# Neighbourhood attention on column bands: split query halves, scores on a band, narrow bias tile, zero-filled probabilities

A Trainium2 kernel in Tile, reviewed for correctness before it was run.

## The reference

~~~python
import math
import jax, jax.numpy as jnp
from jax import lax
import numpy as np
D_MODEL = 2048
BATCH = 1
SEQ = 256
DEPTH = 1
DEC_BATCH = 1
DEC_SEQ = 256
PAST_LEN = 128
GRID_W = 64
HEAD_DIM = 128
NA_HEADS = 8
DN_HEADS = 8
NA_WIDTH = NA_HEADS * HEAD_DIM
DN_WIDTH = DN_HEADS * HEAD_DIM
MIX_WIDTH = NA_WIDTH + DN_WIDTH
NA_ROWS_MAX = 8
NA_COLS = 16
CONV_K = 5
CHUNK = 64
D_FF = -(-8 * D_MODEL // (3 * 256)) * 256
RMS_EPS = 1e-6
L2_EPS = 1e-6
OFF_NA = 0
OFF_DN = OFF_NA + 3 * NA_WIDTH
OFF_Z = OFF_DN + 3 * DN_WIDTH
OFF_B = OFF_Z + DN_WIDTH
OFF_A = OFF_B + 2 * DN_HEADS
IN_COLS = OFF_A + 2 * DN_HEADS
kernel_name = "hybrid_na_gdn_encoder"
def rmsnorm(x, w):
    x32 = x.astype(jnp.float32)
    y = x32 * lax.rsqrt(jnp.mean(x32 * x32, axis=-1, keepdims=True) + RMS_EPS)
    return (y * w.astype(jnp.float32)).astype(x.dtype)
def l2norm(x):
    return x * lax.rsqrt(jnp.sum(x * x, axis=-1, keepdims=True) + L2_EPS)
def neighbourhood_attention(q, k, v, rpb):
    B, L, H, d = q.shape
    rows = L // GRID_W
    kr = min(NA_ROWS_MAX, rows)
    grid = lambda t: t.reshape(B, rows, GRID_W, H, d)
    qg, kg, vg = grid(q * (d ** -0.5)), grid(k), grid(v)
    cols = jnp.arange(GRID_W)
    col_start = jnp.clip(cols - NA_COLS // 2, 0, GRID_W - NA_COLS)
    col_idx = col_start[:, None] + jnp.arange(NA_COLS)[None, :]
    dc_idx = col_idx - cols[:, None] + (NA_COLS - 1)
    def row_block(r):
        rs = jnp.clip(r - kr // 2, 0, rows - kr)
        q_r = lax.dynamic_index_in_dim(qg, r, axis=1, keepdims=False)
        k_band = lax.dynamic_slice_in_dim(kg, rs, kr, axis=1)
        v_band = lax.dynamic_slice_in_dim(vg, rs, kr, axis=1)
        k_win = k_band[:, :, col_idx]
        v_win = v_band[:, :, col_idx]
        dr_idx = rs + jnp.arange(kr) - r + (NA_ROWS_MAX - 1)
        bias = rpb[:, dr_idx[None, :, None], dc_idx[:, None, :]]
        s = jnp.einsum('bchd,brcwhd->bhcrw', q_r, k_win).astype(jnp.float32) + bias.astype(jnp.float32)
        p = jax.nn.softmax(s.reshape(B, H, GRID_W, kr * NA_COLS), axis=-1)
        p = p.reshape(s.shape).astype(v.dtype)
        return jnp.einsum('bhcrw,brcwhd->bchd', p, v_win)
    out = lax.map(row_block, jnp.arange(rows))
    return out.transpose(1, 0, 2, 3, 4).reshape(B, L, H * d)
def centred_depthwise_conv(x, w):
    C = x.shape[-1]
    return lax.conv_general_dilated(
        x, w[:, None, :].astype(x.dtype), window_strides=(1,),
        padding=[(CONV_K // 2, CONV_K // 2)],
        dimension_numbers=('NWC', 'WIO', 'NWC'), feature_group_count=C)
def chunk_gated_delta_rule(q, k, v, g, beta):
    B, L, H, dk = q.shape
    n = L // CHUNK
    chunks = lambda t: t.reshape(B, n, CHUNK, H, -1).transpose(0, 3, 1, 2, 4)
    q = chunks(q * (dk ** -0.5))
    k, v = chunks(k), chunks(v)
    g = jnp.cumsum(g.reshape(B, n, CHUNK, H).transpose(0, 3, 1, 2), axis=-1)
    beta = beta.reshape(B, n, CHUNK, H).transpose(0, 3, 1, 2)
    tri = jnp.tril(jnp.ones((CHUNK, CHUNK), dtype=bool))
    strict = jnp.tril(jnp.ones((CHUNK, CHUNK), dtype=bool), k=-1)
    diff = g[..., :, None] - g[..., None, :]
    decay = jnp.where(tri, jnp.exp(jnp.where(tri, diff, 0.0)), 0.0)
    k_beta = k * beta[..., None]
    v_beta = v * beta[..., None]
    a_mat = jnp.where(strict, jnp.einsum('bhncd,bhnsd->bhncs', k_beta, k) * decay, 0.0)
    eye = jnp.eye(CHUNK, dtype=jnp.float32)
    t_mat = lax.linalg.triangular_solve(eye + a_mat, jnp.broadcast_to(eye, a_mat.shape),
                                        left_side=True, lower=True, unit_diagonal=True)
    u = jnp.einsum('bhncs,bhnse->bhnce', t_mat, v_beta)
    w = jnp.einsum('bhncs,bhnsd->bhncd', t_mat, k_beta * jnp.exp(g)[..., None])
    qk = jnp.where(tri, jnp.einsum('bhncd,bhnsd->bhncs', q, k) * decay, 0.0)
    def step(S, inp):
        q_i, k_i, u_i, w_i, g_i, qk_i = inp
        v_new = u_i - jnp.einsum('bhcd,bhde->bhce', w_i, S)
        o = jnp.einsum('bhcd,bhde->bhce', q_i * jnp.exp(g_i)[..., None], S) \
            + jnp.einsum('bhcs,bhse->bhce', qk_i, v_new)
        g_last = g_i[..., -1]
        S = S * jnp.exp(g_last)[..., None, None] + jnp.einsum(
            'bhcd,bhce->bhde', k_i * jnp.exp(g_last[..., None] - g_i)[..., None], v_new)
        return S, o
    to_scan = lambda t: jnp.moveaxis(t, 2, 0)
    xs = (to_scan(q), to_scan(k), to_scan(u), to_scan(w), to_scan(g), to_scan(qk))
    S0 = jnp.zeros((B, H, dk, v.shape[-1]), jnp.float32)
    _, o = lax.scan(step, S0, xs)
    return o.transpose(1, 0, 3, 2, 4).reshape(B, L, H, -1)
def gated_deltanet_bidir(qkv, z, b, a, conv_w, A_log, dt_bias, norm_w):
    B, L, _ = qkv.shape
    qkv = jax.nn.silu(centred_depthwise_conv(qkv, conv_w).astype(jnp.float32))
    q, k, v = jnp.split(qkv, 3, axis=-1)
    heads = lambda t: t.reshape(B, L, DN_HEADS, HEAD_DIM)
    q, k, v = l2norm(heads(q)), l2norm(heads(k)), heads(v)
    beta = jax.nn.sigmoid(b.astype(jnp.float32)).reshape(B, L, 2, DN_HEADS)
    g = -jnp.exp(A_log.astype(jnp.float32)) * jax.nn.softplus(
        a.astype(jnp.float32).reshape(B, L, 2, DN_HEADS) + dt_bias.astype(jnp.float32))
    flip = lambda t: jnp.flip(t, axis=1)
    o_fwd = chunk_gated_delta_rule(q, k, v, g[:, :, 0], beta[:, :, 0])
    o_bwd = flip(chunk_gated_delta_rule(flip(q), flip(k), flip(v), flip(g[:, :, 1]), flip(beta[:, :, 1])))
    o = o_fwd + o_bwd
    o = o * lax.rsqrt(jnp.mean(o * o, axis=-1, keepdims=True) + RMS_EPS) * norm_w.astype(jnp.float32)
    o = o * jax.nn.silu(heads(z).astype(jnp.float32))
    return o.reshape(B, L, DN_WIDTH)
def encoder_layer(h, norm_mix_w, w_in, na_rpb, dn_conv_w, dn_A_log, dn_dt_bias, dn_norm_w,
                  w_out, norm_ffn_w, w_gate, w_up, w_down):
    B, L, _ = h.shape
    xn = rmsnorm(h, norm_mix_w)
    proj = xn @ w_in
    na = lambda i: proj[..., OFF_NA + i * NA_WIDTH: OFF_NA + (i + 1) * NA_WIDTH].reshape(
        B, L, NA_HEADS, HEAD_DIM)
    y_na = neighbourhood_attention(na(0), na(1), na(2), na_rpb)
    y_dn = gated_deltanet_bidir(proj[..., OFF_DN:OFF_Z], proj[..., OFF_Z:OFF_B],
                                proj[..., OFF_B:OFF_A], proj[..., OFF_A:IN_COLS],
                                dn_conv_w, dn_A_log, dn_dt_bias, dn_norm_w)
    mixed = jnp.concatenate([y_na, y_dn.astype(h.dtype)], axis=-1) @ w_out
    h = h + mixed
    hn = rmsnorm(h, norm_ffn_w)
    return h + (jax.nn.silu(hn @ w_gate) * (hn @ w_up)) @ w_down
def trunk(x, norm_mix_w, w_in, na_rpb, dn_conv_w, dn_A_log, dn_dt_bias, dn_norm_w,
          w_out, norm_ffn_w, w_gate, w_up, w_down, final_norm_w):
    h = x
    for i in range(DEPTH):
        h = encoder_layer(h, norm_mix_w[i], w_in[i], na_rpb[i], dn_conv_w[i], dn_A_log[i],
                          dn_dt_bias[i], dn_norm_w[i], w_out[i], norm_ffn_w[i],
                          w_gate[i], w_up[i], w_down[i])
    return rmsnorm(h, final_norm_w)
def setup_inputs(seed: int = 0) -> dict:
    key = jax.random.key(seed)
    ks = jax.random.split(key, 16)
    f32 = jnp.float32
    nrm = lambda k, shape, fan_in: jax.random.normal(k, shape, f32) * (fan_in ** -0.5)
    gain = lambda k, shape: 1.0 + 0.02 * jax.random.normal(k, shape, f32)
    dt = jnp.exp(jax.random.uniform(ks[7], (DEPTH, 2, DN_HEADS), f32,
                                    math.log(1e-3), math.log(1e-1)))
    return {
        "x_prompt": jax.random.normal(ks[0], (BATCH, SEQ, D_MODEL), f32),
        "x_sample": jax.random.normal(ks[1], (DEC_BATCH, DEC_SEQ, D_MODEL), f32),
        "norm_mix_w": gain(ks[2], (DEPTH, D_MODEL)),
        "w_in": nrm(ks[3], (DEPTH, D_MODEL, IN_COLS), D_MODEL),
        "na_rpb": 0.02 * jax.random.normal(ks[4], (DEPTH, NA_HEADS, 2 * NA_ROWS_MAX - 1, 2 * NA_COLS - 1), f32),
        "dn_conv_w": nrm(ks[5], (DEPTH, CONV_K, 3 * DN_WIDTH), CONV_K),
        "dn_A_log": jnp.log(jax.random.uniform(ks[6], (DEPTH, 2, DN_HEADS), f32, 1.0, 16.0)),
        "dn_dt_bias": dt + jnp.log(-jnp.expm1(-dt)),
        "dn_norm_w": gain(ks[8], (DEPTH, HEAD_DIM)),
        "w_out": nrm(ks[9], (DEPTH, MIX_WIDTH, D_MODEL), MIX_WIDTH),
        "norm_ffn_w": gain(ks[10], (DEPTH, D_MODEL)),
        "w_gate": nrm(ks[11], (DEPTH, D_MODEL, D_FF), D_MODEL),
        "w_up": nrm(ks[12], (DEPTH, D_MODEL, D_FF), D_MODEL),
        "w_down": nrm(ks[13], (DEPTH, D_FF, D_MODEL), D_FF),
        "final_norm_w": gain(ks[14], (D_MODEL,)),
    }
def reference(x_prompt, x_sample, norm_mix_w, w_in, na_rpb, dn_conv_w, dn_A_log, dn_dt_bias,
              dn_norm_w, w_out, norm_ffn_w, w_gate, w_up, w_down, final_norm_w):
    y_prompt = trunk(x_prompt, norm_mix_w, w_in, na_rpb, dn_conv_w, dn_A_log, dn_dt_bias,
                     dn_norm_w, w_out, norm_ffn_w, w_gate, w_up, w_down, final_norm_w)
    y_sample = trunk(x_sample, norm_mix_w, w_in, na_rpb, dn_conv_w, dn_A_log, dn_dt_bias,
                     dn_norm_w, w_out, norm_ffn_w, w_gate, w_up, w_down, final_norm_w)
    return (y_prompt, y_sample)
_drawn_inputs = setup_inputs
def setup_inputs(seed=0):
    import zlib
    import numpy as np
    out = dict(_drawn_inputs(seed))
    spreads = {}
    factors = {'norm_mix_w': 3.866,
     'na_rpb': 45.881,
     'dn_norm_w': 6.195,
     'norm_ffn_w': 11.796,
     'final_norm_w': 7.759}
    for name, (base, spread) in spreads.items():
        noise = np.random.default_rng([zlib.crc32(name.encode()), seed]).standard_normal(out[name].shape)
        drawn = base * np.exp(spread * noise) if base else spread * noise
        out[name] = __import__('jax').numpy.asarray(drawn.astype(out[name].dtype))
    for name, factor in factors.items():
        out[name] = (out[name] * factor).astype(out[name].dtype)
    return out
~~~

## The kernel before

This version passed the check below.

Parts that the change does not touch are left out, as marked.

~~~python
from contextlib import ExitStack
import concourse.bass as bass
import concourse.tile as tile
from concourse import mybir
from concourse.masks import make_identity
from concourse._compat import with_exitstack
F32 = mybir.dt.float32
F32R = mybir.dt.float32r
BF16 = mybir.dt.bfloat16
I32 = mybir.dt.int32
AF = mybir.ActivationFunctionType
ALU = mybir.AluOpType
AX = mybir.AxisListType
PSUM = bass.MemoryType.PSUM
DRAM = bass.MemoryType.DRAM
P = 128
T = 512
D = 2048
KT = D // P
H = 8
NB = 2
L = 256
C = 64
FF = 5632
NFF = FF // P
SEG = 4
NSEG = NFF // SEG
NPAIR = NFF // 2
GROUP = 7
NGROUP = 2
SEG0 = NGROUP * GROUP // 2
FIRST_SEG, MID_SEG, LAST_SEGS = 9, 7, (8, 10)
EPS = 1e-6
QSCALE = 128 ** -0.5
BLK = 16
AHEAD = 120
NA_START = 5
NA_GAP = 13
PV_GAP = 5
KQ_START = 20
KQ_GAP = 8
CORE_START = 2
S_GAP = 3
R_GAP = 2
LANE_START = 4
EARLY = 3
N_GAP = 2
FIN_GAP = 5
LANE_WORK = 1800
WARM = 56
DECAY_HEAD = 2
DECAY_ROWS = 11
def r32(ap):
    return ap.bitcast(F32)
@with_exitstack
def hybrid_encoder(ctx: ExitStack, tc: tile.TileContext, xT, w_in, w_ba, w_out, w_gate,
                   w_up, w_down, w_group, nw_mix, nw_ffn, nw_fin, na_bias, conv_w, lane_par,
                   dn_nw, y):
    nc = tc.nc
    act = nc.scalar.activation
    tt = nc.vector.tensor_tensor
    ts = nc.vector.tensor_scalar
    stt = nc.vector.scalar_tensor_tensor
    pin = tc.keep_in_program_order
    def mm(*a, **k):
        pin(nc.tensor.matmul(*a, **k))
    def transpose(*a):
        pin(nc.tensor.transpose(*a))
    cons = ctx.enter_context(tc.tile_pool(name="cons", bufs=1, side="left"))
    wp = ctx.enter_context(tc.tile_pool(name="wp", bufs=2, side="left"))
    cp_cm = tc.tile_pool(name="cp", bufs=1, side="right")
    cp = cp_cm.__enter__()
    xp_cm = tc.tile_pool(name="xp", bufs=1, side="left")
    xp = xp_cm.__enter__()
    dp = ctx.enter_context(tc.tile_pool(name="dp", bufs=1, space=DRAM))
    pg = ctx.enter_context(tc.tile_pool(name="pg", bufs=3, space=PSUM))
    ones = cons.tile([P, P], F32, name="ones")
    nc.vector.memset(ones, 1.0)
    ones_r = cons.tile([P, 1], F32R, name="ones_r")
    act(out=ones_r, in_=ones[:, :1], func=AF.Copy)
    ident = cons.tile([P, P], F32, name="ident")
    make_identity(nc, ident)
    epsc = cons.tile([P, 1], F32, name="epsc")
    nc.vector.memset(epsc, EPS)
    nwm = cons.tile([P, KT], F32, name="nwm")
    nc.sync.dma_start(nwm, nw_mix)
    nwf = cons.tile([P, KT], F32, name="nwf")
    nc.gpsimd.dma_start(nwf, nw_ffn)
    nwl = cons.tile([P, KT], F32, name="nwl")
    nc.gpsimd.dma_start(nwl, nw_fin)
    cw = cons.tile([P, 24, 5], F32, name="cw")
    nc.gpsimd.dma_start(cw, conv_w)
    lpar = cons.tile([P, 2], F32, name="lpar")
    nc.gpsimd.dma_start(lpar, lane_par)
    dnw = cons.tile([P, 1], F32, name="dnw")
    nc.gpsimd.dma_start(dnw, dn_nw)
    s_ba = dp.tile([4, 32, T], F32, name="s_ba")
    s_qq = dp.tile([4, H, NB, C], F32, name="s_qq")
    s_kq = dp.tile([H, P, 2, T], F32, name="s_kq")
    s_gram = dp.tile([4, H * NB, C, 2, C], F32, name="s_gram")
    s_uq = dp.tile([H * NB, 2, C, 4, 2, C], F32, name="s_uq")
    s_na = dp.tile([H, P, T], F32, name="s_na")
    s_h1 = dp.tile([KT, P, T], F32, name="s_h1")
    s_h2 = dp.tile([KT, P, T], F32, name="s_h2")
    s_act = dp.tile([NPAIR, P, 2 * T], F32, name="s_act")
    def split(hi, lo, src, scale=None):
        if scale is None:
            act(out=hi, in_=src, func=AF.Copy)
            tt(lo, src, r32(hi), ALU.subtract)
        else:
            act(out=hi, in_=src, func=AF.Copy, scale=scale)
            stt(lo, src, scale, r32(hi), ALU.mult, ALU.subtract)
    def load_w(src, shape):
        raw = wp.tile([P] + shape, F32, tag="raw", bufs=3, name="w_raw")
        nc.sync.dma_start(raw, src)
        hi = wp.tile([P] + shape, F32R, tag="hi", bufs=3, name="w_hi")
        lo = wp.tile([P] + shape, F32R, tag="lo", bufs=3, name="w_lo")
        with tc.high_priority(offset=AHEAD):
            split(hi, lo, raw)
        return hi, lo
    def mm3(ps, wh, wl, xh, xl, start, stop):
        mm(ps, wh, xh, start=start, stop=False)
        mm(ps, wh, xl, start=False, stop=False)
        mm(ps, wl, xh, start=False, stop=stop)
    def newton_rsqrt(out, x, pool):
        a = pool.tile(list(x.shape), F32, tag="nw", bufs=2, name="nw")
# ... lines 127 to 129 left out
        for _ in range(3):
            stt(a, out, -0.5, x, ALU.mult, ALU.mult)
            tt(a, a, out, ALU.mult)
            stt(out, a, 1.5, out, ALU.add, ALU.mult)
    chains = []
    side = []
    vector_work = []
    def advance(queue):
        while queue:
            try:
                next(queue[0])
                return
            except StopIteration:
                queue.pop(0)
# ... lines 144 to 165 left out
    def col_tile(src, xs):
        ps = pg.tile([P, T], F32, tag="g", name="ps_g")
        half_gemm(ps, src[0], xs[:8], True, False)
        half_gemm(ps, src[1], xs[8:], False, True)
        return ps
    def rstd_bcast(ssq_ps, out, pool, bufs=2, tag="sq"):
        sd = pool.tile([P, T], F32, tag=tag, bufs=bufs, name="sd")
        act(out=sd, in_=ssq_ps, func=AF.Sqrt, scale=1.0 / D, bias=epsc)
        for i in range(0, T, P):
            nc.vector.reciprocal(out[:, i:i + P], sd[:, i:i + P])
    xhi = [xp.tile([P, 8, T], F32R, tag=f"x{i}", name=f"xhi{i}") for i in range(2)]
    xlo = [xp.tile([P, 8, T], F32R, tag=f"x{i + 2}", name=f"xlo{i}") for i in range(2)]
    xs = [(xhi[k // 8][:, k % 8], xlo[k // 8][:, k % 8]) for k in range(KT)]
    wk_cm = tc.tile_pool(name="wk", bufs=1, side="left", reuse_waits="tile")
    wk = wk_cm.__enter__()
    psm = ctx.enter_context(tc.tile_pool(name="psm", bufs=3, space=PSUM))
    pso = ctx.enter_context(tc.tile_pool(name="pso", bufs=1, space=PSUM))
    def sm_tile():
        return psm.tile([P, T], F32, tag="s", name="ps_s")
    kkq = cp.tile([P, C, 2, C], F32, tag="c", name="kkq")
    rstd = wk.tile([P, T], F32, tag="rstd", name="rstd")
    ini_cm = tc.tile_pool(name="ini", bufs=1, side="right", reuse_waits="tile")
    ini = ini_cm.__enter__()
    xr = [ini.tile([P, 2, T], F32, tag=f"xr{j}", name="x_raw") for j in range(8)]
    ba_raw = wp.tile([P, KT, 32], F32, tag="raw", bufs=3, name="ba_raw")
    baw = ini.tile([P, KT, 32], F32, tag="baw", name="ba_w")
    k0w = []
    def split_x(j):
        for i in range(2):
            k = 2 * j + i
            x, w = xr[j][:, i], nwm[:, k:k + 1]
            pin(act(out=xs[k][0], in_=x, func=AF.Copy, scale=w))
            stt(xs[k][1], x, w, r32(xs[k][0]), ALU.mult, ALU.subtract)
    ps = sm_tile()
# ... lines 200 to 202 left out
    def load_k0(i, k):
        if k == 0:
            k0w.append((wp.tile([P, 8, P], F32R, tag="hi", bufs=3, name="w_hi"),
                        wp.tile([P, 8, P], F32R, tag="lo", bufs=3, name="w_lo"),
                        wp.tile([P, 8, P], F32, tag="raw", bufs=3, name="w_raw")))
# ... lines 208 to 228 left out
    def token_rstd():
        acc = ini.tile([P, T], F32, tag="acc", name="ssq_acc")
        for k in range(KT):
            sq = acc if k == 0 else ini.tile([P, T], F32, tag="sq", bufs=2, name="x_sq")
# ... lines 233 to 239 left out
    def evac(ps, tag, bufs=1, pool=None):
        t = (pool or wk).tile([P, T], F32, tag=tag, bufs=bufs, name="ev_" + tag)
        pin(tt(t, ps, rstd, ALU.mult))
        return t
    ps_ba = pso.tile([P, T], F32, tag="o0", name="ps_ba")
# ... lines 245 to 249 left out
    ps_k0 = pg.tile([P, T], F32, tag="g", name="ps_g")
# ... lines 251 to 256 left out
    ps_k1 = pg.tile([P, T], F32, tag="g", name="ps_g")
    half_gemm(ps_k1, w_in[2, 0], xs[:8], True, False)
    token_rstd()
    ba = wk.tile([P, T], F32, tag="xi", bufs=2, name="ba")
    tt(ba, ps_ba, rstd, ALU.mult)
    nc.gpsimd.dma_start(s_ba.rearrange("g r t -> (g r) t"), ba)
    POS = ((0, 3), (1, 2))
    half = (slice(0, 64), slice(64, 128))
    def ranged(ap, pp):
        a = ap.rearrange("p (b c t) -> p b c t", b=NB, c=4)
        return a[:, :, 0:4:3] if pp == 0 else a[:, :, 1:3]
    def conv_silu(ps, ct, out):
        xi = evac(ps, "xi", 2)
        ac = wk.tile([P, T], F32, tag="cacc", bufs=1, name="cacc")
# ... lines 271 to 281 left out
    na_cm = tc.tile_pool(name="na", bufs=1, side="right", reuse_waits="tile")
    na = na_cm.__enter__()
    def kq_post(h, kq, sqh, sql):
# ... lines 285 to 298 left out
        for b, gv in enumerate(grams):
            gs = na.tile([P, 2, 2, C], F32, tag=("kT", "vT")[b], name="gs")
# ... lines 301 to 305 left out
        qrow = na.tile([32, T], F32, tag="vn", name="qrow")
# ... lines 307 to 313 left out
    ln_cm = tc.tile_pool(name="ln", bufs=1, side="right", reuse_waits="tile")
    ln = ln_cm.__enter__()
    tab = wk.tile([P, 3, 4, 16], F32, tag="scs", name="tab")
    scs, egk, egq = tab[:, 0], tab[:, 1], tab[:, 2]
    rqs = wk.tile([P, 2, 16], F32, tag="rqs", name="rqs")
    egl = wk.tile([P, P], F32, tag="egl", name="egl")
    def vec(nm, w=C):
        return ln.tile([P, w], F32, tag=nm, name=nm)
    gt = {}
    def gates():
# ... lines 324 to 355 left out
        G, NG = vec("G"), vec("NG")
        nc.vector.tensor_tensor_scan(G[half[0]], on[half[0]], g[half[0]], 0.0, ALU.mult, ALU.add)
        nc.vector.tensor_tensor_scan(G[half[1], ::-1], on[half[1]], g[half[1], ::-1], 0.0,
                                     ALU.mult, ALU.add)
        ts(NG, G, -1.0, None, ALU.mult)
        tot = vec("tot", 1)
        nc.vector.tensor_copy(tot[half[0]], G[half[0], C - 1:C])
        nc.vector.tensor_copy(tot[half[1]], G[half[1], 0:1])
        beta = vec("beta")
        act(out=beta, in_=bl, func=AF.Exp, scale=-1.0)
        ts(beta, beta, 1.0, None, ALU.add)
        nc.vector.reciprocal(beta, beta)
        kd, eg, el = vec("kd", 2 * C), vec("eg"), vec("el", 1)
        act(out=kd[:, :C], in_=G, func=AF.Exp, scale=-1.0, bias=tot)
        act(out=eg, in_=G, func=AF.Exp)
        act(out=el, in_=tot, func=AF.Exp)
        nc.vector.tensor_copy(kd[:, C:], kd[:, :C])
        dg = vec("dg", P)
        ts(dg, ident, el, None, ALU.mult)
        E = ln.tile([P, C, C], F32, tag="E", name="E")
        nc.gpsimd.memset(E, 0.0)
        gt.update(G=G, NG=NG, beta=beta, kd=kd, eg=eg, dg=dg, E=E)
    def decays(s0, s1):
        G, NG, E = gt["G"], gt["NG"], gt["E"]
        for s in range(s0, s1):
            pin(act(out=E[half[0], s, s:], in_=G[half[0], s:], func=AF.Exp,
                    bias=NG[half[0], s:s + 1]))
            pin(act(out=E[half[1], s, :s + 1], in_=G[half[1], :s + 1], func=AF.Exp,
                    bias=NG[half[1], s:s + 1]))
    def lanes():
        beta, kd, eg, dg, E = (gt[n] for n in ("beta", "kd", "eg", "dg", "E"))
# ... lines 387 to 389 left out
        for sl in quarters:
            nc.gpsimd.dma_start(kkq[half[0], sl].rearrange("p s w c -> p s (w c)"), gram[:, sl])
        for d in range(2):
            nc.gpsimd.dma_start(qq[half[d]], s_qq.rearrange("k h b t -> (k h b) t"))
        yield from pause(LANE_START)
        for q, sl in enumerate(quarters):
            pin(nc.scalar.copy(kkq[half[1], sl], kkq[half[0], sl]))
            if q % 2:
                yield
        def norms(src, nm):
            x, s, r = vec(nm + "x"), vec(nm + "s"), vec(nm + "r")
            pin(ts(x, src, EPS, None, ALU.add))
            newton_rsqrt(r, x, ln)
            tt(s, x, r, ALU.mult)
            return s, r
        dgk = kkq.rearrange("p s w c -> p (s w c)")[:, 0:C * 2 * C:2 * C + 1]
        nk, rk = norms(dgk, "nk")
# ... lines 407 to 409 left out
        for i in range(2):
            ts(rqd[:, i * C:i * C + C], rq, QSCALE, None, ALU.mult)
        egd = vec("egd", 4 * C)
        for i in range(2):
            stt(egd[:, i * C:i * C + C], eg, -1.0, rk, ALU.mult, ALU.mult)
            nc.vector.tensor_copy(egd[:, (2 + i) * C:(3 + i) * C], eg)
        Dm, ndm, rb = vec("Dm"), vec("ndm"), vec("rb")
        tt(rb, rk, beta, ALU.mult)
# ... lines 418 to 420 left out
        LN = {(0, 0): 0, (0, 1): 16, (0, 2): 64 + 16, (0, 3): 64,
# ... lines 422 to 436 left out
        ps = sm_tile()
        mm(ps[:, :P], ones, dg, start=True, stop=True)
        nc.scalar.copy(egl, ps[:, :P])
        ps = sm_tile()
# ... lines 441 to 450 left out
        W = ln.tile([P, C, C], F32, tag="E", name="W")
        Wf = W.rearrange("p s c -> p (s c)")
        nc.gpsimd.memset(W, 0.0)
        nc.vector.memset(Wf[half[0], 0:C * C:C + 1], 1.0)
        nc.vector.tensor_copy(Wf[half[1], 0:C * C:C + 1], Dm[half[1]])
        work = 0
        for c in range(1, C):
            for s0 in range(0, c, BLK):
                s1 = min(s0 + BLK, c)
                n, j = s1 - s0, c - s0
                pr = ln.tile([P, BLK * C], F32, tag="prod", bufs=2, name="prod")
                pv = pr[:, :n * j].rearrange("p (s j) -> p s j", j=j)
                tt(pv, W[:, s0:s1, s0:c], kkq[:, c, 0, None, s0:c].broadcast_to([P, n, j]),
                   ALU.mult)
                nc.vector.tensor_reduce(W[:, s0:s1, c], pv, AX.X, ALU.add)
                work += 2 * n * j + 200
            if work > LANE_WORK:
                work = 0
                yield
        for d in range(2):
            for q in range(2):
                sl = slice(q * 32, q * 32 + 32)
                if d == 0:
                    tt(kkq[h0, sl, 0], W[h0, sl], rb[h0, sl, None].broadcast_to([64, 32, C]),
                       ALU.mult)
                else:
                    tt(kkq[h1, sl, 0], W[h1, :, sl].rearrange("p s c -> p c s"),
                       nk[h1, sl, None].broadcast_to([64, 32, C]), ALU.mult)
                yield
            for (hf, st), l0 in LN.items():
                if l0 // 64 == d:
                    nc.gpsimd.dma_start(
                        s_uq[:, hf, :, st].rearrange("n s w c -> n s (w c)"),
                        kkq[l0:l0 + 16].rearrange("p s w c -> p s (w c)"))
    for h in range(H):
        kq = wk.tile([P, 2, T], F32, tag="kq", bufs=2, name="kq")
        if h == 1:
            half_gemm(ps_k1, w_in[2, 1], xs[8:], False, True)
        ps = (ps_k0, ps_k1)[h] if h < 2 else col_tile(w_in[2 * h], xs)
        conv_silu(ps, 8 + h, kq[:, 0])
        ps = ps_q0 if h == 0 else col_tile(w_in[2 * h + 1], xs)
        conv_silu(ps, h, kq[:, 1])
        sq = na.tile([P, T], F32, tag="qT", name="q_sq")
        pin(act(out=sq, in_=kq[:, 1], func=AF.Square))
        sqh = na.tile([P, T], F32R, tag="s0", name="sqh")
        sql = na.tile([P, T], F32R, tag="s1", name="sql")
        split(sqh, sql, sq)
        if h == 0:
            gates()
        if h >= DECAY_HEAD:
            s0 = (h - DECAY_HEAD) * DECAY_ROWS
            decays(s0, min(C, s0 + DECAY_ROWS))
        nc.gpsimd.dma_start(s_kq[h], kq)
        chains.append(kq_post(h, kq, sqh, sql))
    def attend(h, qT, kT, v):
        bias = na.tile([P, 2, L], F32, tag="bias", bufs=2, name="bias")
        nc.gpsimd.dma_start(bias, na_bias[h])
        yield from pause(NA_START)
        pq = []
        for b in range(NB):
            ps = sm_tile()
            pq.append(ps)
            for qi in range(2):
                mm(ps[:, qi * L:qi * L + L], qT[:, b * L + qi * P:b * L + qi * P + P],
                   kT[:, b * L:b * L + L], start=True, stop=True)
        sc = []
        for b in range(NB):
            s = na.tile([P, 2, L], F32, tag=f"s{b}", name="na_s")
            sc.append(s)
            tt(s, pq[b].rearrange("p (q k) -> p q k", q=2), bias, ALU.add)
            mx = na.tile([P, 2], F32, tag="mx", bufs=2, name="mx")
            nc.vector.tensor_reduce(mx, s, AX.X, ALU.max, negate=True)
            sm = na.tile([P, 2], F32, tag="sm", bufs=2, name="sm")
            for qi in range(2):
                act(out=s[:, qi], in_=s[:, qi], func=AF.Exp, bias=mx[:, qi:qi + 1],
                    accum_out=sm[:, qi:qi + 1])
            nc.vector.reciprocal(sm, sm)
            for qi in range(2):
                act(out=s[:, qi], in_=s[:, qi], func=AF.Copy, scale=sm[:, qi:qi + 1])
        yield from pause(NA_GAP)
        while not v:
# ... lines 532 to 535 left out
        vn = na.tile([P, 4, P], F32, tag="vn", name="vn")
        nc.scalar.copy(vn, pv.rearrange("p (i d) -> p i d", i=4))
        pT = []
        for b in range(NB):
            pt = sm_tile()
            for kt in range(2):
                for qi in range(2):
                    transpose(pt[:, kt * L + qi * P:kt * L + qi * P + P],
                              sc[b][:, qi, kt * P:kt * P + P], ident)
            t = na.tile([P, 2, L], F32, tag=("pT", "pU")[b], name="pT")
            nc.scalar.copy(t, pt.rearrange("p (q k) -> p q k", q=2))
            pT.append(t)
        yield from pause(PV_GAP)
        no = na.tile([P, T], F32, tag="s0", name="na_o")
        po = sm_tile()
        for b in range(NB):
            for kt in range(2):
                mm(po[:, b * L:b * L + L], vn[:, b * 2 + kt], pT[b][:, kt],
                   start=(kt == 0), stop=(kt == 1))
        nc.scalar.copy(no, po)
        nc.gpsimd.dma_start(s_na[h], no)
    for h in range(H):
        ps = col_tile(w_in[16 + 3 * h], xs)
        qT = na.tile([P, T], F32, tag="qT", name="qT")
        pin(stt(qT, ps, QSCALE, rstd, ALU.mult, ALU.mult))
        ps = col_tile(w_in[16 + 3 * h + 1], xs)
        kT = evac(ps, "kT", 1, na)
        v = []
        chains.append(attend(h, qT, kT, v))
        ps = col_tile(w_in[16 + 3 * h + 2], xs)
        v.append(evac(ps, "vT", 1, na))
    dr_cm = tc.tile_pool(name="dr", bufs=1, side="right", reuse_waits="tile")
    state = {}
    waiting = []
    def open_recurrence():
        if state or vector_work:
            return
        ln_cm.__exit__(None, None, None)
        dr = dr_cm.__enter__()
        UQ = []
        for i in range(4):
            u = dr.tile([P, 4, 2, P], F32, tag=f"uq{i}", name=f"uq{i}")
            nc.gpsimd.memset(u, 0.0)
            UQ.append(u)
        state.update(dr=dr, UQ=UQ,
                     dmix=cp.tile([P, 2, H, T], F32R, tag="c", name="dmix"))
    prepared, outputs, gate, traced, finished = {}, {}, {}, set(), set()
    def prepare(h, vT):
# ... lines 584 to 587 left out
        kq = wk.tile([P, 2, T], F32, tag="kq", bufs=2, name="kq2")
        nc.sync.dma_start(kq, s_kq[h])
        for b in range(NB):
            for hf in range(2):
                nc.gpsimd.dma_start(
                    uq[b][half[hf], :, :, hf * C:hf * C + C].rearrange("s i w c -> s (i w) c"),
                    s_uq[h * NB + b, hf].rearrange("s i w c -> s (i w) c"))
# ... lines 595 to 599 left out
        vn = na.tile([P, NB, 2, P], F32, tag=("vT", "s1")[h % 2], name="dvn")
        nc.scalar.copy(vn, pv.rearrange("p (b q d) -> p b q d", b=NB, q=2))
        kd = dr.tile([P, 3, NB, P], F32, tag="kd", bufs=2, name="kd")
        pk4 = pk.rearrange("p (b q d) -> p b q d", b=NB, q=2)
        for st in range(3):
            pp = 0 if st in (0, 3) else 1
            tt(kd[:, st], pk4[:, :, pp],
               scs[:, st, h * NB:h * NB + NB, None].broadcast_to([P, NB, P]), ALU.mult)
        prepared[h] = (uq, kq, vn, kd)
        yield
    def recur(h):
        dr = state["dr"]
        uq, kq, vn, kd = prepared[h]
        os_ = na.tile([P, 2, NB, P], F32, tag="bias", bufs=2, name="os")
        O = pso.tile([P, T], F32, tag=f"o{h % 2}", name="ps_o") \
            .rearrange("p (q b e) -> p q b e", q=2, b=NB)
        S = None
        for st in range(4):
            pp = 0 if st in (0, 3) else 1
            dirs = (0, 1) if st < 2 else (1, 0)
            if S is None:
                rv = vn[:, :, pp]
            else:
                yield from pause(S_GAP)
                pks = sm_tile().rearrange("p (w b e) -> p w b e", w=2, b=NB)
                for w in range(2):
                    for hf in range(2):
                        for b in range(NB):
                            c0 = b * L + pp * P + hf * C
                            mm(pks[half[hf], w, b], kq[:, w, c0:c0 + C], S[:, dirs[hf], b],
                               start=True, stop=True)
                l0 = h * NB
                rv = dr.tile([P, NB, P], F32, tag=f"r{h % 2}", name="r")
                for b in range(NB):
                    stt(rv[:, b], pks[:, 0, b], egk[:, st, l0 + b:l0 + b + 1], vn[:, b, pp],
                        ALU.mult, ALU.add)
                for b in range(NB):
                    eq = egq[:, st, l0 + b:l0 + b + 1]
                    if st == 2:
                        stt(os_[:, pp, b], pks[:, 1, b], eq, os_[:, pp, b], ALU.mult, ALU.add)
                    else:
                        act(out=os_[:, pp, b], in_=pks[:, 1, b], func=AF.Copy, scale=eq)
                yield from pause(R_GAP)
            pn = sm_tile()
            pn3 = pn.rearrange("p (w b e) -> p w b e", w=2, b=NB)[:, 0]
            for b in range(NB):
                mm(pn3[:, b], uq[b][:, st, 0], rv[:, b], start=True, stop=True)
            n = dr.tile([P, NB, P], F32, tag=f"n{h % 2}", name="n")
            nc.scalar.copy(n, pn3)
            yield from pause(N_GAP)
            if st < 3:
                pS = [None, None]
                for hf in range(2):
                    t = sm_tile() if hf else pg.tile([P, T], F32, tag="g", name="ps_s")
                    pS[dirs[hf]] = t[:, :2 * P].rearrange("p (b e) -> p b e", b=NB)
                for b in range(NB):
                    for hf in range(2):
                        mm(pS[dirs[hf]][:, b], kd[half[hf], st, b], n[half[hf], b],
                           start=True, stop=True)
                Sn = dr.tile([P, 2, NB, P], F32, tag=f"S{h % 2}", bufs=2, name="S")
                if S is None:
                    for d in range(2):
                        nc.scalar.copy(Sn[:, d], pS[d])
                else:
                    for d in range(2):
                        ch = st if d == 0 else 3 - st
                        for b in range(NB):
                            lane = d * 64 + ch * 16 + h * NB + b
                            stt(Sn[:, d, b], S[:, d, b], egl[:, lane:lane + 1], pS[d][:, b],
                                ALU.mult, ALU.add)
                S = Sn
            for b in range(NB):
                mm(O[:, pp, b], uq[b][:, st, 1], n[:, b], start=(st == 0 and b == 0),
                   stop=(st > 1), skip_group_check=True)
            if st > 1:
# ... lines 675 to 677 left out
    def recur_pair(h):
# ... lines 679 to 681 left out
        yield from together(recur(h), recur(h + 1))
        side.append(finish_pair(h))
    def finish_pair(h):
        dr, dmix = state["dr"], state["dmix"]
        ssq = dr.tile([P, 2, 2, NB], F32, tag="ssq", bufs=2, name="ssq")
        yo = na.tile([P, T], F32, tag="pT", name="yo")
# ... lines 688 to 694 left out
        rs = dr.tile([P, 2, 2, NB], F32, tag="rs", bufs=2, name="rs_o")
# ... lines 696 to 714 left out
        for i in range(2):
            if i:
                yo = na.tile([P, T], F32, tag="pT", name="yo")
# ... lines 718 to 728 left out
    for h in range(0, H, 2):
        vT = []
        for i in range(2):
# ... lines 732 to 737 left out
            vT.append(na.tile([P, T], F32, tag=("qT", "kT")[i], name="dvT"))
            conv_silu(ps, 16 + h + i, vT[i])
        waiting.append((h, vT))
        start_waiting()
        for i in range(h, h + 2):
# ... lines 743 to 748 left out
    nmh = xp.tile([P, 8, T], F32R, tag="x0", name="nmh")
    nml = xp.tile([P, 8, T], F32R, tag="x2", name="nml")
    h1 = [xp.tile([P, 8, T], F32, tag=f"x{2 * i + 1}", name=f"h1_{i}") for i in range(2)]
# ... lines 752 to 761 left out
    for i in pairs:
        ps = pg.tile([P, T], F32, tag="g", name="ps_g")
# ... lines 764 to 769 left out
    for i in pairs[:EARLY]:
        ps = pg.tile([P, T], F32, tag="g", name="ps_g")
# ... lines 772 to 782 left out
    st_cm = tc.tile_pool(name="st", bufs=1, side="right", reuse_waits="tile")
    st = st_cm.__enter__()
    hks = []
    for i, (ps, wh, wl) in zip(pairs[:2], early):
        mm3(ps, wh[:, 7], wl[:, 7], dns[7][0], dns[7][1], False, True)
        hk = st.tile([P, T], F32, tag="hk", bufs=2, name="hk")
# ... lines 789 to 792 left out
    hp_cm = tc.tile_pool(name="hp", bufs=1, side="left", reuse_waits="tile")
    hp = hp_cm.__enter__()
    XC = [hp.tile([P, 7, 2, L], F32R, tag=f"xc{k}", name="xc") for k in range(8)]
    ga_cm = tc.tile_pool(name="gA", bufs=1, side="left", reuse_waits="tile")
    gA = ga_cm.__enter__()
    acc = gA.tile([P, T], F32, tag="acc", name="ssq_acc2")
    A11, S3, S1, A12, S2, S4, A22 = range(7)
    for n, i in enumerate(pairs):
# ... lines 801 to 803 left out
        else:
            hk = st.tile([P, T], F32, tag="hk", bufs=2, name="hk")
# ... lines 806 to 809 left out
            else:
                ps = pg.tile([P, T], F32, tag="g", name="ps_g")
# ... lines 812 to 815 left out
        if i < 8:
            cmb = st.tile([P, 7, L], F32, tag="cmb", name="cmb")
            a21 = st.tile([P, L], F32, tag="a21", name="a21")
# ... lines 819 to 830 left out
        sq = acc if n == 0 else st.tile([P, T], F32, tag="sq", name="h_sq")
# ... lines 832 to 849 left out
    def w_split(src):
        n = src.shape[1]
        hi = wp.tile([P, 8, P], F32R, tag="hi", bufs=3, name="w_hi")[:, :n]
        lo = wp.tile([P, 8, P], F32R, tag="lo", bufs=3, name="w_lo")[:, :n]
# ... lines 854 to 868 left out
    def block(w4, sums, xc, ix, p1_pool, new_out, opened=None, lead=False):
# ... lines 870 to 872 left out
        with tc.high_priority(offset=3 * AHEAD):
            b11, b21, b22 = [wp.tile([P, 8, P], F32, tag="raw", bufs=3, name=nm)[:, :n]
# ... lines 875 to 878 left out
        def bank(pool_, tag, nm):
            return pool_.tile([P, T], F32, tag=tag, name=nm).rearrange("p (a t) -> p a t", a=2)
# ... lines 881 to 893 left out
        p1 = p1_pool.tile([P, L], F32, tag="p1", name="p1")
# ... lines 895 to 900 left out
        p7 = fp.tile([P, 2, L], F32, tag="p7", name="p7")
# ... lines 902 to 917 left out
        u2 = fp.tile([P, L], F32, tag="u2", name="u2")
# ... lines 919 to 931 left out
    def token_rstd2():
        ps = sm_tile()
        mm(ps, ones, acc, start=True, stop=True)
        state["rstd2"] = gA.tile([P, T], F32, tag="acc", name="rstd2")
        rstd_bcast(ps, state["rstd2"], state["fp"], 1, "p7")
    def open_gate():
        st_cm.__exit__(None, None, None)
        cp_cm.__exit__(None, None, None)
        sA_pool = ctx.enter_context(tc.tile_pool(name="sA", bufs=1, side="right",
                                                 reuse_waits="tile"))
        state["new_sA"] = lambda: sA_pool.tile([P, 2, SEG, T], F32R, tag="sA", name="aA")
        state["gb_cm"] = tc.tile_pool(name="gB", bufs=1, side="right", reuse_waits="tile")
        state["gB"] = state["gb_cm"].__enter__()
        state["fp_cm"] = tc.tile_pool(name="fp", bufs=1, side="right", reuse_waits="tile")
        state["fp"] = state["fp_cm"].__enter__()
        state["sA"] = state["new_sA"]()
    def scaled(src, f, pool, new_out, opened=None):
        w4 = (src[f, 0], src[f, 1], src[f + 1, 0], src[f + 1, 1])
        sums = weight_sums(w4, lambda nm: pool.tile([P, 8, P], F32, tag=nm, name="w_" + nm))
# ... lines 951 to 954 left out
    for p in range(NPAIR):
        g4 = scaled(w_gate, 2 * p, gA,
                    lambda: state["fp"].tile([P, 4, L], F32, tag="g4", name="ga"),
                    open_gate if p == 0 else None)
        act(out=g4, in_=g4, func=AF.Silu)
        u4 = scaled(w_up, 2 * p, state["gB"],
                    lambda: state["fp"].tile([P, 4, L], F32, tag="u4", bufs=2, name="up"))
# ... lines 962 to 974 left out
    ht = ctx.enter_context(tc.tile_pool(name="ht", bufs=1, side="left", reuse_waits="tile"))
    hT = [ht.tile([P, 8, T], F32, tag=f"h{i}", name=f"hT{i}") for i in range(2)]
# ... lines 977 to 980 left out
    hq_cm = tc.tile_pool(name="hq", bufs=1, side="left", reuse_waits="tile")
    hq = hq_cm.__enter__()
    fq = ctx.enter_context(tc.tile_pool(name="fq", bufs=1, side="right", reuse_waits="tile"))
    state["fp"] = fq
    XD = [hq.tile([P, 7, 2, L], F32R, tag=f"xd{k}", name="xd") for k in range(GROUP)]
    ix = (0, 3, 4, 1, 5, 6, 2)
    def ring(shape, nm):
        return fq.tile([P] + shape, F32, tag="ra", bufs=5, name=nm)
# ... lines 989 to 997 left out
    def load_act(s, a, pairs=range(2)):
        for i in pairs:
            raw = ring([2 * T], "raw_a")
            nc.gpsimd.dma_start(raw, s_act[2 * s + i])
            split(a[:, 0, 2 * i:2 * i + 2].rearrange("p k t -> p (k t)"),
                  a[:, 1, 2 * i:2 * i + 2].rearrange("p k t -> p (k t)"), raw)
        return a
    def load_keep(s, j):
        raw = qp.tile([P, 2, SEG, P], F32, tag="kr", bufs=2, name="wd_raw")
        nc.sync.dma_start(raw, w_down[s - SEG0, j])
        split(keep[0][:, j], keep[1][:, j], raw)
    def down(s, a, beside=None, first=False, residual=False):
        for j in range(8):
# ... lines 1011 to 1014 left out
            ps = [pg.tile([P, T], F32, tag="g", name="ps_g"), sm_tile()]
# ... lines 1016 to 1020 left out
            for i in range(2):
                hk = hrow(2 * j + i)
                if first:
                    nc.scalar.copy(hk, ps[i])
                else:
                    tt(hk, hk, ps[i], ALU.add)
            if residual:
                plus(hcol(j), s_h2[2 * j:2 * j + 2].rearrange("i p t -> p i t"))
    def group_sums(g, j):
        return weight_sums([w_group[g, j, i] for i in range(4)],
                           lambda nm: ring([GROUP, P], "w_" + nm))
    def down_group(g, s):
        a = state["new_sA"]()
        sums = [group_sums(g, 0)]
        def new_out():
            out = ring([4, L], "out")
            if j < 7:
                sums.append(group_sums(g, j + 1))
            return out
        for j in range(8):
            out = block([w_group[g, j, i] for i in range(4)], sums[j], XD, ix, fq, new_out,
# ... lines 1042 to 1044 left out
            if j in (2, 4):
                load_act(s, a, [j // 4])
        return a
    def down_half(s, aseg, t0, t1, keep):
        for j in range(8):
            wh, wl = keep[0][:, j], keep[1][:, j]
            for i in range(2):
                ps = pg.tile([P, T], F32, tag="g", name="ps_g")
# ... lines 1053 to 1058 left out
    def final_norm(b, acc):
# ... lines 1060 to 1062 left out
        for i in range(2):
            mm(ps[:, i:i + 1], acc[:, i * P:i * P + P], ones[:, :1], start=True, stop=True)
        sd = cons.tile([P, 2], F32, tag="sd", bufs=2, name="sd3")
        act(out=sd, in_=ps[:, :2], func=AF.Sqrt, scale=1.0 / D, bias=epsc)
        nc.vector.reciprocal(sd, sd)
        dgs = qp.tile([P, 2, P], F32, tag="dgs", name="dgs")
        for i in range(2):
            ts(dgs[:, i], ident, sd[:, i:i + 1], None, ALU.mult)
        yield from pause(3 if b == 0 else 0)
        rs = sm_tile()[:, :L]
        mm(rs, ones, dgs.rearrange("p i t -> p (i t)"), start=True, stop=True)
        if b:
            out = r32(state["new_sA"]()).rearrange("p a k t -> p (a k t)") \
                .rearrange("p (k t) -> p k t", t=L)
        for k, n in ((0, 2), (2, 2), (4, 4), (8, 4), (12, 4)):
            yo = out[:, k:k + n] if b else ring([n, L], "yo")
            tt(yo, hT[k // 8][:, k % 8:k % 8 + n, t0:t1],
               rs[:, None, :].broadcast_to([P, n, L]), ALU.mult)
            nc.sync.dma_start(y[b, k // 4, :, k % 4:k % 4 + n], yo)
            yield
    def finish(s, aseg, b, keep):
        t0, t1 = b * L, b * L + L
        acc = qp.tile([P, L], F32, tag="acc", bufs=2, name="ssq_acc3")
        for n in down_half(s, aseg, t0, t1, keep):
            hk = hrow(n)[:, t0:t1]
            sq = acc if n == 0 else qp.tile([P, L], F32, tag="fsq", bufs=2, name="f_sq")
# ... lines 1089 to 1092 left out
            pump()
        chains.append(final_norm(b, acc))
    down(FIRST_SEG, state["sA"], 0, True)
    a = down_group(0, MID_SEG)
# ... lines 1097 to 1099 left out
    qp = ctx.enter_context(tc.tile_pool(name="qp", bufs=1, side="left", reuse_waits="tile"))
    last = load_act(LAST_SEGS[1], qp.tile([P, 2, SEG, T], F32R, tag="last", name="aq"))
    keep = [qp.tile([P, 8, 2, SEG, P], F32R, tag=f"r{i}", name="wd") for i in range(2)]
# ... lines 1103 to 1107 left out
def _layout(i):
    import numpy as np
    f = {k: np.asarray(v) for k, v in i.items()}
    out = {}
    x = np.concatenate([f["x_prompt"].reshape(L, D), f["x_sample"].reshape(L, D)], 0)
    out["xT"] = x.T.reshape(8, 2, P, T).transpose(0, 2, 1, 3)
    def tiles(w):
        k, n = w.shape
        return w.reshape(2, 8, P, n // P, P).transpose(3, 0, 2, 1, 4)
    w_in = f["w_in"][0]
    nt = tiles(w_in[:, :7168])
# ... lines 1119 to 1125 left out
    out["w_in"] = nt[order]
    out["w_ba"] = w_in[:, 7168:].reshape(KT, P, 32).transpose(1, 0, 2)
    out["w_out"] = tiles(f["w_out"][0])
    out["w_gate"] = tiles(f["w_gate"][0])
    out["w_up"] = tiles(f["w_up"][0])
    wd = f["w_down"][0]
    n = NGROUP * GROUP * 2 * P
    out["w_down"] = wd[n:].reshape(-1, SEG, P, 8, 2, P).transpose(0, 3, 2, 4, 1, 5)
    out["w_group"] = wd[:n].reshape(NGROUP, GROUP, 2, P, 8, 2, P).transpose(0, 4, 5, 2, 3, 1, 6) \
        .reshape(NGROUP, 8, 4, P, GROUP, P)
    for nm, src in (("nw_mix", f["norm_mix_w"][0]), ("nw_ffn", f["norm_ffn_w"][0]),
                    ("nw_fin", f["final_norm_w"])):
        out[nm] = src.reshape(KT, P).T
    t = np.arange(L)
    r, c = t // C, t % C
    cs = np.clip(c - 8, 0, C - 16)
    dr = r[None, :] - r[:, None] + 7
    dc = c[None, :] - c[:, None] + 15
    inside = (c[None, :] >= cs[:, None]) & (c[None, :] < cs[:, None] + 16)
    bias = np.where(inside[None], f["na_rpb"][0][:, dr, np.clip(dc, 0, 30)], np.float32(-1e30))
    out["na_bias"] = bias.reshape(H, 2, P, L).transpose(0, 2, 1, 3)
    out["conv_w"] = f["dn_conv_w"][0].reshape(5, 24, P).transpose(2, 1, 0)
    par = np.stack([f["dn_dt_bias"][0], f["dn_A_log"][0]], -1)
    out["lane_par"] = np.broadcast_to(par[:, None, :, None, :], (2, 4, H, NB, 2)).reshape(P, 2)
    out["dn_nw"] = f["dn_norm_w"][0].reshape(P, 1)
    return {k: np.ascontiguousarray(v) for k, v in out.items()}
_NAMES = ["xT", "w_in", "w_ba", "w_out", "w_gate", "w_up", "w_down", "w_group", "nw_mix", "nw_ffn", "nw_fin",
          "na_bias", "conv_w", "lane_par", "dn_nw"]
def kernel(**inputs):
    import numpy as _np
# ... lines 1156 to 1162 left out
    for name in _NAMES:
        a = lay[name]
        arrays[f"in_{name}_dram"] = a
        args.append(nc.dram_tensor(f"in_{name}_dram", a.shape, _mybir.dt.from_np(a.dtype), kind="ExternalInput").ap())
    out = nc.dram_tensor("out_0_dram", (NB, 4, P, 4, L), _mybir.dt.float32, kind="ExternalOutput").ap()
    with _tile.TileContext(nc) as tc:
        hybrid_encoder(tc, *args, out)
    r = _run(nc, [arrays], core_ids=[0])
    got = _np.asarray(r.results[0]["out_0_dram"]).reshape(NB, 4, P, 4, L)
    got = got.transpose(0, 4, 1, 3, 2).reshape(NB, 1, L, D)
    return _np.ascontiguousarray(got[0]), _np.ascontiguousarray(got[1])
~~~

## The change

Each query column sees only 16 key columns, so the 64 columns of a row are split into two halves of 32 queries. Each half is scored against a band of 40 key columns in all four rows, instead of against all 256 keys. Queries are regrouped by half when the projection leaves PSUM, and the scale moves from Q to K. Scores and softmax run on the band, the other columns of the probability tile are zeroed on GpSimd, and the transposes put the queries back into token order.

~~~diff
--- before.py
+++ after.py
@@ -46,8 +46,9 @@
 EARLY = 3
 N_GAP = 2
 FIN_GAP = 5
 LANE_WORK = 1800
+HALF, BAND = 32, 40
 WARM = 56
 DECAY_HEAD = 2
 DECAY_ROWS = 11
 def r32(ap):
@@ -501,26 +502,36 @@
             s0 = (h - DECAY_HEAD) * DECAY_ROWS
             decays(s0, min(C, s0 + DECAY_ROWS))
         nc.gpsimd.dma_start(s_kq[h], kq)
         chains.append(kq_post(h, kq, sqh, sql))
+    def by_rows(ap, b):
+        return ap[:, b * L:b * L + L].rearrange("p (r c) -> p r c", r=4)
+    def part(s, c0, shift, n):
+        a = s.rearrange("p q k -> p (q k)")[:, c0:]
+        return bass.AP(a.tensor, a.offset,
+                       [a.ap[0], (L + shift * (C - BAND if shift > 0 else BAND), 2), (C, 4), (1, n)])
     def attend(h, qT, kT, v):
-        bias = na.tile([P, 2, L], F32, tag="bias", bufs=2, name="bias")
+        bias = na.tile([P, 2, 4 * BAND], F32, tag="bias", bufs=2, name="bias")
         nc.gpsimd.dma_start(bias, na_bias[h])
         yield from pause(NA_START)
         pq = []
         for b in range(NB):
             ps = sm_tile()
             pq.append(ps)
             for qi in range(2):
-                mm(ps[:, qi * L:qi * L + L], qT[:, b * L + qi * P:b * L + qi * P + P],
-                   kT[:, b * L:b * L + L], start=True, stop=True)
+                k0 = qi * (C - BAND)
+                mm(ps[:, qi * 4 * BAND:(qi + 1) * 4 * BAND], qT[:, (2 * qi + b) * P:(2 * qi + b + 1) * P],
+                   by_rows(kT, b)[:, :, k0:k0 + BAND], start=True, stop=True)
         sc = []
         for b in range(NB):
-            s = na.tile([P, 2, L], F32, tag=f"s{b}", name="na_s")
-            sc.append(s)
-            tt(s, pq[b].rearrange("p (q k) -> p q k", q=2), bias, ALU.add)
+            full = na.tile([P, 2, L], F32, tag=f"s{b}", name="na_s")
+            sc.append(full)
+            s = part(full, 0, 1, BAND)
+            nc.gpsimd.memset(part(full, BAND, -1, C - BAND), 0.0)
+            tt(s, pq[b][:, :8 * BAND].rearrange("p (q r c) -> p q r c", q=2, r=4),
+               bias.rearrange("p q (r c) -> p q r c", r=4), ALU.add)
             mx = na.tile([P, 2], F32, tag="mx", bufs=2, name="mx")
-            nc.vector.tensor_reduce(mx, s, AX.X, ALU.max, negate=True)
+            nc.vector.tensor_reduce(mx, s, AX.XY, ALU.max, negate=True)
             sm = na.tile([P, 2], F32, tag="sm", bufs=2, name="sm")
             for qi in range(2):
                 act(out=s[:, qi], in_=s[:, qi], func=AF.Exp, bias=mx[:, qi:qi + 1],
                     accum_out=sm[:, qi:qi + 1])
@@ -539,9 +550,9 @@
         for b in range(NB):
             pt = sm_tile()
             for kt in range(2):
                 for qi in range(2):
-                    transpose(pt[:, kt * L + qi * P:kt * L + qi * P + P],
+                    transpose(by_rows(pt, kt)[:, :, qi * HALF:qi * HALF + HALF],
                               sc[b][:, qi, kt * P:kt * P + P], ident)
             t = na.tile([P, 2, L], F32, tag=("pT", "pU")[b], name="pT")
             nc.scalar.copy(t, pt.rearrange("p (q k) -> p q k", q=2))
             pT.append(t)
@@ -556,11 +567,14 @@
         nc.gpsimd.dma_start(s_na[h], no)
     for h in range(H):
         ps = col_tile(w_in[16 + 3 * h], xs)
         qT = na.tile([P, T], F32, tag="qT", name="qT")
-        pin(stt(qT, ps, QSCALE, rstd, ALU.mult, ALU.mult))
+        pin(tt(qT.rearrange("p (q r c) -> p r q c", q=2, c=HALF),
+               ps.rearrange("p (r q c) -> p r q c", q=2, c=HALF),
+               rstd.rearrange("p (r q c) -> p r q c", q=2, c=HALF), ALU.mult))
         ps = col_tile(w_in[16 + 3 * h + 1], xs)
-        kT = evac(ps, "kT", 1, na)
+        kT = na.tile([P, T], F32, tag="kT", name="kT")
+        pin(stt(kT, ps, QSCALE, rstd, ALU.mult, ALU.mult))
         v = []
         chains.append(attend(h, qT, kT, v))
         ps = col_tile(w_in[16 + 3 * h + 2], xs)
         v.append(evac(ps, "vT", 1, na))
@@ -1142,9 +1156,12 @@
     dr = r[None, :] - r[:, None] + 7
     dc = c[None, :] - c[:, None] + 15
     inside = (c[None, :] >= cs[:, None]) & (c[None, :] < cs[:, None] + 16)
     bias = np.where(inside[None], f["na_rpb"][0][:, dr, np.clip(dc, 0, 30)], np.float32(-1e30))
-    out["na_bias"] = bias.reshape(H, 2, P, L).transpose(0, 2, 1, 3)
+    bias = bias.reshape(H, 4, C, 4, C)
+    out["na_bias"] = np.stack([bias[:, :, q * HALF:q * HALF + HALF, :, k:k + BAND]
+                               .reshape(H, P, 4 * BAND)
+                               for q, k in ((0, 0), (1, C - BAND))], 2)
     out["conv_w"] = f["dn_conv_w"][0].reshape(5, 24, P).transpose(2, 1, 0)
     par = np.stack([f["dn_dt_bias"][0], f["dn_A_log"][0]], -1)
     out["lane_par"] = np.broadcast_to(par[:, None, :, None, :], (2, 4, H, NB, 2)).reshape(P, 2)
     out["dn_nw"] = f["dn_norm_w"][0].reshape(P, 1)
~~~

## The check

The check is the build for the chip, then a run in the instruction-level simulator with its race detector on. The run must end, and the outputs must be finite and agree with the reference within bounds. The ways it can end:

A. it passes
B. a data race: two accesses to the same memory (SBUF, PSUM or DRAM) that nothing orders, a PSUM bank conflict among them
C. a semaphore race: a wait that different increments can meet, or an increment or clear that is not ordered with a wait and can change what the wait sees
D. deadlock or hang: instructions wait on each other for ever, whether the build finds the cycle, the simulator stops, or the run times out
E. NaN or inf turns up in an output or on the way
F. wrong values: finite, but they differ from the reference by more than the check allows
G. a read of memory that was never written or still holds another tile's data, or an access out of bounds
H. the build refuses the kernel: no space, an operand or instruction that the hardware rules do not allow, or a check of the builder such as low-precision accumulation
I. the chip stops the program with an error

## The review, before the run

**Band width.** L = 256 gives four rows, so every query sees all four. For query columns 0..31 the window start is at most 23 and the last key 38, inside 0..39. For columns 32..63 the start is at least 24, inside 24..63. `HALF, BAND = 32, 40` and `k0 = qi * (C - BAND)` (0 or 24) cover both.

**Query order.** The output view `"p (q r c) -> p r q c"` has r = 8, which is (b, row). Half q, batch b therefore starts at q·256 + b·128, and the stationary slice `(2 * qi + b) * P` matches. `ps` and `rstd` are read in token order with the same logical indices. Scale is applied once, now on `kT`.

**Host bias.** The slices are (H,4,32,4,40), reshaped to (H,128,160) and stacked on axis 2, giving (H,128,2,160). This agrees with `[P, 2, 4 * BAND]`, with partition = row·32 + column as in the score matmul.

**Hand-built access pattern.**
- `part(full, 0, 1, BAND)` starts at 0 with half step 256+24 = 280. The second half starts at row column 24, and the last element is 280+192+39 = 511.
- `part(full, BAND, -1, C - BAND)` starts at 40 with step 216. The second half starts at 256, column 0, and its last element is 256+192+23 = 471.
- Together they name each of the 512 elements once. Dim 0 is kept from the tile, so no later dim steps a partition.

**Uninitialised reads.** The transposes read whole 128-column blocks of `full`: the band from the normalising Copy and the rest from `nc.gpsimd.memset`. PSUM is read only at `[:, :8 * BAND]`, 320 columns, all written by the two matmuls.

**Return to token order.** `by_rows(pt, kt)[:, :, qi * HALF:...]` puts query (row, c) at row·64 + qi·32 + c. The two `qi` blocks interleave and fill all 256 columns. Token-major V and the final matmul are unaffected.

**PSUM.** A score bank uses 320 of 512 columns. Each matmul opens and closes its own group, and the fp32 transposes do not accumulate. A later start in the bank clears only bits, as the Trainium skill's page "PSUM — Partial Sum Buffer" states.

**Slots.** `s0` and `s1` keep their shapes and order in the code. `bias` is now 320 floats while `os_` shares its tag at 512. Slots take the largest size, and tag `raw` already mixes sizes (`ba_raw` and `w_raw`). The memset can claim `s0`/`s1` earlier than the add did, but only after the preceding tile of that tag is released. No cycle appears.

**Ordering.** GpSimd and VectorE now write interleaved, disjoint bytes of one tile. Either may be the first writer after the slot's former owner, such as `no` with its store. Both must wait for that release, and the transposes must wait for both the memset and the Copy. Tile derives these from the accesses because the pattern keeps `a.tensor`. The race detector must also accept the interleaving.

**Instruction rules.**
- The DVE operands have at most three free dims. Each `tt` has one PSUM input.
- `AX.XY` reduces [P,2,4,40] to [P,2].
- `accum_out` sums a [4,40] stream into one value per partition.
- The matmul output is [P,160] for a [P,4,40] moving operand, and the transpose output is [P,4,32]. Element counts agree; a builder comparing ranks would refuse them.

**Numerics.** In-band masked keys keep −1e30 and exponentiate to zero. Every query has 64 live keys, so the sum is positive. Removed columns had probability zero before. Only the rounding of the scale moves.

**Least trusted place:** the `part` view with its two writers, `nc.gpsimd.memset(part(full, BAND, -1, C - BAND), 0.0)` and `tt(s, ...)`, followed by the unequal operand ranks.

Chances: A 81%, B 4%, C 1%, D 2%, E 1%, F 3%, G 2%, H 5%, I 1%.

Forecast: A

## The result

The version passed the check. It also gave the right result on a Trainium2 chip.

## An earlier try

An earlier version of this change was refused by the build:

~~~text
AssertionError: matmul: the stationary operand (lhsT) lowers to [[512, 128], [64, 4], [1, 32]], which must be a [K, M] pattern with exactly one free dimension (got 3 dims including the partition dim); slice or rearrange lhsT so its free dims merge (the compiler back end: "RHS AP can only have one free dimension")
  line 146, in pump: advance(chains)
  line 141, in advance: next(queue[0])
  line 522, in attend: mm(ps[:, qi * 4 * BAND:(qi + 1) * 4 * BAND], by_rows(qT, b)[:, :, c0:c0 + HALF],
  line 67, in mm: pin(nc.tensor.matmul(*a, **k))
~~~

From that version to this one:

~~~diff
--- before.py
+++ after.py
@@ -512,20 +512,20 @@
     def attend(h, qT, kT, v):
         bias = na.tile([P, 2, 4 * BAND], F32, tag="bias", bufs=2, name="bias")
         nc.gpsimd.dma_start(bias, na_bias[h])
         yield from pause(NA_START)
         pq = []
         for b in range(NB):
             ps = sm_tile()
             pq.append(ps)
             for qi in range(2):
-                c0, k0 = qi * HALF, qi * (C - BAND)
-                mm(ps[:, qi * 4 * BAND:(qi + 1) * 4 * BAND], by_rows(qT, b)[:, :, c0:c0 + HALF],
+                k0 = qi * (C - BAND)
+                mm(ps[:, qi * 4 * BAND:(qi + 1) * 4 * BAND], qT[:, (2 * qi + b) * P:(2 * qi + b + 1) * P],
                    by_rows(kT, b)[:, :, k0:k0 + BAND], start=True, stop=True)
         sc = []
         for b in range(NB):
             full = na.tile([P, 2, L], F32, tag=f"s{b}", name="na_s")
             sc.append(full)
             s = part(full, 0, 1, BAND)
             nc.gpsimd.memset(part(full, BAND, -1, C - BAND), 0.0)
             tt(s, pq[b][:, :8 * BAND].rearrange("p (q r c) -> p q r c", q=2, r=4),
                bias.rearrange("p q (r c) -> p q r c", r=4), ALU.add)
@@ -562,21 +562,24 @@
         for b in range(NB):
             for kt in range(2):
                 mm(po[:, b * L:b * L + L], vn[:, b * 2 + kt], pT[b][:, kt],
                    start=(kt == 0), stop=(kt == 1))
         nc.scalar.copy(no, po)
         nc.gpsimd.dma_start(s_na[h], no)
     for h in range(H):
         ps = col_tile(w_in[16 + 3 * h], xs)
         qT = na.tile([P, T], F32, tag="qT", name="qT")
-        pin(stt(qT, ps, QSCALE, rstd, ALU.mult, ALU.mult))
+        pin(tt(qT.rearrange("p (q r c) -> p r q c", q=2, c=HALF),
+               ps.rearrange("p (r q c) -> p r q c", q=2, c=HALF),
+               rstd.rearrange("p (r q c) -> p r q c", q=2, c=HALF), ALU.mult))
         ps = col_tile(w_in[16 + 3 * h + 1], xs)
-        kT = evac(ps, "kT", 1, na)
+        kT = na.tile([P, T], F32, tag="kT", name="kT")
+        pin(stt(kT, ps, QSCALE, rstd, ALU.mult, ALU.mult))
         v = []
         chains.append(attend(h, qT, kT, v))
         ps = col_tile(w_in[16 + 3 * h + 2], xs)
         v.append(evac(ps, "vT", 1, na))
     dr_cm = tc.tile_pool(name="dr", bufs=1, side="right", reuse_waits="tile")
     state = {}
     waiting = []
     def open_recurrence():
         if state or vector_work:
~~~

## Which parts matter

Each of these was run through the same check:

- the change without its part at lines 514 to 522 (from `mm(ps[:, qi * L:qi * L + L], qT[:, b * L + qi * P:b * L + qi * P + P],`) of the kernel before: was refused by the build ("AssertionError: tensor_tensor free size mismatch: AP[0] has 512 elements per partition, AP[2] has 320 elements per partition /   line 165, in half_gemm: pump() /   line 146, in pump: advance(chains)")

## Why

**Band coverage.** The reference clips the window start to 0..48. Query column 31 starts at 23 and ends at key 38; query column 32 starts at 24. `HALF, BAND = 32, 40` gives bands 0..39 and 24..63. With `BAND` at 39 the second band would start at 25 and query 32 would lose key 24: finite wrong values (not run). L = 256 has four rows, so all rows stay in every band.

**Stationary operand.** This is what the earlier try decides. It passed `by_rows(qT, b)[:, :, c0:c0 + HALF]`, which lowers to `[[512, 128], [64, 4], [1, 32]]`, and the build refused the two free dims. The present version regroups while evacuating PSUM: `qT.rearrange("p (q r c) -> p r q c", q=2, c=HALF)`. With r = batch·4 + row, half q of batch b fills 128 contiguous columns from q·256 + b·128, exactly `(2 * qi + b) * P`. Exchanging `qi` and `b` there would build and score the wrong queries (not run).

The moving operand `by_rows(kT, b)[:, :, k0:k0 + BAND]` keeps two free dims and was accepted. So was the transpose output `by_rows(pt, kt)[:, :, qi * HALF:qi * HALF + HALF]`. The data input of the transposes, `sc[b][:, qi, kt * P:kt * P + P]`, remains one contiguous run because the tile keeps all 256 key columns.

**Scale.** The query evacuation lost `QSCALE`, and `pin(stt(kT, ps, QSCALE, rstd, ALU.mult, ALU.mult))` gained it, so it enters the score once.

**Two writers of one tile.** `part(full, 0, 1, BAND)` has a half step of 280 and ends at 511. `part(full, BAND, -1, C - BAND)` has a half step of 216 and ends at 471. Together they name each of the 512 elements once. Had the zero part used 280, its second half would begin at 320: elements 256..279 would stay unwritten and the last row would land at 512..535, past the tile (not run).

The pattern is built on `a.tensor`. That lets Tile tie both writers to the tile and make the whole-block transposes wait for them. The race detector stayed silent.

**Slot reuse.** The memset can now be the first writer of tags `s0` and `s1`, on GpSimd. For the next head, `s0` was last held by `no`, whose store `nc.gpsimd.dma_start(s_na[h], no)` is also issued from GpSimd. `advance` drives `queue[0]` until it ends, so one head's store is traced before the next head's memset. The holder comes first in code order and the waiter second, and no cycle forms. Tracing two `attend` chains interleaved could have put the memset first (not run).

**PSUM.** Each batch writes 2 × 160 = 320 columns of its bank, and the add reads `pq[b][:, :8 * BAND]`, the same 320. Reading the full 512 would have met columns these two matmuls never wrote.

**Shapes that move together.** Keeping the old score matmuls, add and reduction beside the new bias tile was refused: 512 elements per partition against 320. That shows the bias tile and the add depend on each other. It says nothing about the memset, the band limits or the ordering.

**Not settled.** No run removed the memset alone, changed `BAND` or altered the `part` steps; the partial version lacked the memset too, but the build refused it before it could run. Nothing shown tells whether Tile treats the two writers as disjoint or serialises them. The earlier build stopped at its first refusal, so it says nothing about the lines after it.

## On a chip

For a hand-built pattern, the Trainium skill's page "SBUF — State Buffer" says a later step runs on along the same partition, and that the back end bounds the pattern only against the whole tensor. The code's last offsets, 511 and 471 within a 512-element row, keep it inside. The run on a Trainium2 chip gave the right result, so little is left open beyond other runs and timing.

## The review in hindsight

The forecast was right. The deciding steps were the two `part` patterns worked out to 511 and 471 and shown to cover the tile once, and the query order reduced to q·256 + b·128 to match `(2 * qi + b) * P`.

There is one real gap. Under "Instruction rules" the review counted elements and feared "a builder comparing ranks would refuse them". It never stated the rule that governs this code, that the stationary operand may have only one free dimension. The slice was checked for position and not for contiguity, although that is why the queries are regrouped at all. The earlier try was refused on exactly this point. The ranks it distrusted were accepted.

On slot reuse, "No cycle appears" was asserted. The argument was available: `advance` finishes one chain before the next, so the GpSimd store of `no` precedes the next head's GpSimd memset.

## What to carry to other kernels

When a matmul is narrowed to a strided subset, check the two operands separately: in the runs above the builder refused a stationary operand with two free dims and accepted the moving operand and a transpose output with them. Regrouping the data while it leaves PSUM makes the stationary slice contiguous.
For a hand-built access pattern, compute the first and last offset of every block and check that the writers cover what is later read; the SBUF page says the chip runs past the row's end in the same partition.
When one tile of an elementwise operation shrinks, shrink its partners with it: the partial version was refused for 512 against 320 elements.
